# A change to a kernel

A Trainium2 kernel in Tile. Each change is traced through the code before it is run; then its result is given, and at the end why.

## The inputs

From the reference program:

~~~python
D_MODEL = 1024
BATCH = 1
SEQ = 1024
DEPTH = 2
GRID_W = 64
CTX_LEN = 256
MIX_WIDTH = D_MODEL
N_MIXERS = 4
GROUP_WIDTH = MIX_WIDTH // N_MIXERS
HEAD_DIM = 64
RWKV_HEADS = GROUP_WIDTH // HEAD_DIM
DECAY_LORA = 64
ICLR_LORA = 64
GATE_LORA = 128
READ_COLS = GATE_LORA + GROUP_WIDTH
STATE_COLS = 2 * GROUP_WIDTH + 2 * DECAY_LORA + 2 * ICLR_LORA
RWKV_COLS = READ_COLS + STATE_COLS
POOL_WINDOWS = (2, 4, 8, 16)
POOL_GROUP_DIM = GROUP_WIDTH // len(POOL_WINDOWS)
FOURIER_GROUPS = 4
FOURIER_GROUP_DIM = GROUP_WIDTH // FOURIER_GROUPS
CONV_WIDTH = 31
N_IN = RWKV_COLS + GROUP_WIDTH + GROUP_WIDTH + 2 * GROUP_WIDTH
D_FF = -(-8 * D_MODEL // (3 * 256)) * 256
RMS_EPS = 1e-6
GN_EPS = 64e-5
LN_EPS = 1e-5
POS_BASE = 10000.0
kernel_name = 'hybrid_rwkv7_pool_fnet_conformer_dit'
~~~

The reference program's inputs, by name, type and shape:

~~~text
x: float32 [1, 1024, 1024]
c: float32 [1, 1024]
ctx: float32 [1, 256, 1024]
c_ctx: float32 [1024]
w_mod: float32 [2, 1024, 6144]
b_mod: float32 [2, 6144]
norm1_g: float32 [2, 1024]
norm2_g: float32 [2, 1024]
w_in: float32 [2, 1024, 2176]
w_out: float32 [2, 1024, 1024]
rwkv_mu_prev: float32 [2, 1152]
rwkv_mu_next: float32 [2, 1152]
rwkv_w0: float32 [2, 2, 256]
rwkv_w2: float32 [2, 2, 64, 256]
rwkv_a0: float32 [2, 2, 256]
rwkv_a2: float32 [2, 2, 64, 256]
rwkv_g2: float32 [2, 128, 256]
rwkv_k_k: float32 [2, 256]
rwkv_k_a: float32 [2, 256]
rwkv_r_k: float32 [2, 4, 64]
rwkv_gn_w: float32 [2, 256]
rwkv_gn_b: float32 [2, 256]
pool_w: float32 [2, 4, 64, 64]
pool_scale: float32 [2, 256]
fourier_w: float32 [2, 256, 256]
conv_dw_w: float32 [2, 31, 256]
conv_dw_b: float32 [2, 256]
conv_ln_g: float32 [2, 256]
conv_ln_b: float32 [2, 256]
conv_pw: float32 [2, 256, 256]
ffn_w_in: float32 [2, 1024, 5632]
ffn_w_out: float32 [2, 2816, 1024]
final_norm_g: float32 [1024]
~~~

## The kernel

This version passes the check below. Parts that the changes do not touch are left out, as marked.

~~~python
import math
from contextlib import contextmanager
import numpy as np
import concourse.bass as bass
from concourse import mybir
F32 = mybir.dt.float32
F32R = mybir.dt.float32r
AF = mybir.ActivationFunctionType
ALU = mybir.AluOpType
PSUM = bass.MemoryType.PSUM
DRAM = bass.MemoryType.DRAM
L = 2
D = 1024
T = 1024
TC = 256
NK = 8
NIN = 17
G = 256
NFF = 22
GRID_W = 64
TBS = [("x", 0, 512), ("x", 512, 512), ("c", 0, 256)]
EC = math.exp(-0.5)
PASS = 1e-3 / 2.4
GAPS = 14
MLAG = 4
CLAG = (4, 1, 2)
SIDE = 0
SOLVE = 4
TAPS = 8
FPRI = 0
CPRI = 0
BPRI = 0
RPRI = 0
POOLSOLVE = 0
PREPG = 8
WRING = 3
F2 = 8
M2 = 4
T2 = 73
OUTACT = 0
POOLLO = 1
SPRI = 1000
PSLOW = 0
OLAG = 4
SIDEP = 2
MODP = 2
MK = 7
FR = 'c2'
FILL = ((2.6, 1.2, 0.9), (2.3, 1.0, 0.9))
LA = 2
NC = 14
SHP = ()
ORD = (1, 0)
EARLY = 0
RB = 1
OFILL = (1.0, 0.3, 0.8, 1.0)
LOP = (0, 2, 4)
SPV = ('11', 'T1', 'T2')
FF2 = ((0, 4), (4, 8), (8, 12), (12, 16), (16, 18), (18, 22))
POOL_W = (2, 4, 8, 16)
CB_GL, CB_R, CB_K, CB_V, CB_W, CB_A, CB_POOL, CB_FOUR, CB_CA, CB_CB = 0, 1, 3, 5, 7, 8, 9, 11, 13, 15
PV = [("n1g", 8), ("n2g", 8), ("bmod", 48), ("mup", 9), ("mun", 9), ("w0", 4), ("a0", 4), ("kk", 2), ("ka", 2),
      ("rk", 2), ("gnw", 2), ("gnb", 2), ("psc", 2), ("dwb", 2), ("lng", 2), ("lnb", 2), ("dww", 62)]
PV_OFF, _o = {}, 0
for _n, _w in PV:
    PV_OFF[_n] = _o
    _o += _w
PV_N = _o
CV = [("ident", 128), ("id64", 64), ("ones", 128), ("blk", 128), ("hs", 512), ("mask", 128), ("c64", 128), ("s64", 128), ("pinv", 2),
      ("pedge", 32), ("eps", 4), ("altcol", 2), ("tinit", 256)]
CV_OFF, _o = {}, 0
for _n, _w in CV:
    CV_OFF[_n] = _o
    _o += _w
CV_N = _o
def tile_hybrid_dit(tc, I, out, dbg=None, nlayers=L):
    nc = tc.nc
    from contextlib import ExitStack
    es = ExitStack()
    with es:
        cpool = es.enter_context(tc.tile_pool(name="cpool", bufs=1))
        big = es.enter_context(tc.tile_pool(name="big", bufs=1))
        pps = es.enter_context(tc.tile_pool(name="pps", bufs=1, space=PSUM))
        dr = es.enter_context(tc.tile_pool(name="dr", bufs=1, space=DRAM))
        K = _Kernel(tc, nc, cpool, big, pps, dr, I, out, dbg)
        K.run(nlayers)
class _Kernel:
    NB = {"t2": T2, "f2": F2, "c2": 10, "cp": 2, "m2": M2, "ps": 2, "pb": 2, "pc": 2, "pf": 2}
    NG = 6
    def __init__(s, tc, nc, cpool, big, pps, dr, I, out, dbg):
        s.tc, s.nc, s.cpool, s.big, s.pps, s.dr, s.I, s.out, s.dbg = tc, nc, cpool, big, pps, dr, I, out, dbg
        s.n = s.ngp = s.ndense = 0
        s.lo_eng = nc.vector
    def nm(s, base):
        s.n += 1
        return f"{base}{s.n}"
    def t2(s, dt=F32, tag="t2"):
        return s.big.tile([128, 512], dt, tag=tag, name=s.nm(tag + "_"), bufs=s.NB[tag])
    def f2(s, dt=F32):
        return s.t2(dt, "f2")
    def g(s):
        return s.big.tile([128, 128], F32, tag="g", name=s.nm("g_"), bufs=s.NG)
    def ps(s, tag="ps"):
        return s.pps.tile([128, 512], F32, tag=tag, name=s.nm(tag + "_"), bufs=s.NB[tag])
    def gps(s):
        s.ngp += 1
        return s.ps(("ps", "pc", "pb")[s.ngp % 3])
    def rows(s, nrow, segs, tag="t2"):
        res = [[None, None, None] for _ in range(nrow)]
        for r in res:
            if "x" in segs:
                r[0], r[1] = s.t2(tag=tag), s.t2(tag=tag)
        if "c" in segs:
            for a in range(0, nrow, 2):
                t = s.t2(tag=tag)
                for b in range(min(2, nrow - a)):
                    res[a + b][2] = t[:, b * 256:(b + 1) * 256]
        return res
    def act_row(s, segs):
        r = [None, None, None]
        for i, (seg, o, n) in enumerate(TBS):
            if seg not in segs:
                continue
            if seg == "x":
                r[i] = (s.t2(F32R), s.t2(F32R))
            else:
                t = s.t2(F32R)
                r[i] = (t[:, 0:256], t[:, 256:512])
        return r
    def mm(s, o, l, r, start, stop):
        s.nc.tensor.matmul(o, l, r, start=start, stop=stop)
    @contextmanager
    def low(s, by=40000):
        s.tc.cur_priority += by
        yield
        s.tc.cur_priority -= by
    def dump(s, name, ap, off=0):
        if s.dbg and name in s.dbg:
            w = ap.shape[-1]
            s.nc.sync.dma_start(s.dbg[name][:, off:off + w], ap)
    def lab(s, x):
        s.label = x
        if s.dbg is not None:
            s.dbg.setdefault("_labs", []).append((s.nc.cur_bb.bb.instructions[-1].name, x))
    def consts(s):
        nc = s.nc
        s.fg = s.cpool.tile([128, 8], F32, name="fg")
        s.cc = s.cpool.tile([128, 8, 2], F32, name="cc")
        nc.sync.dma_start(s.cc, s.I["cc"])
        s.sc = s.cpool.tile([128, 8, 2], F32, name="sc")
        nc.scalar.activation(s.sc, s.cc, AF.Silu)
        s.pv = [s.cpool.tile([128, PV_N], F32, name=f"pv{l}") for l in range(L)]
        cv = s.cpool.tile([128, CV_N], F32, name="cv")
        s.C = {n: cv[:, CV_OFF[n]:CV_OFF[n] + w] for n, w in CV}
        nc.sync.dma_start(cv, s.I["cv"])
        for l in range(L):
            nc.sync.dma_start(s.pv[l], s.I["pv"][l])
        nc.sync.dma_start(s.fg, s.I["fg"])
        s.mod = [s.cpool.tile([128, 2, 48], F32, name=f"mod{l}") for l in range(L)]
        s.dv = []
        for l in range(L):
            d = s.cpool.tile([128, 85], F32, name=f"dv{l}")
            t = s.cpool.tile([128, 9], F32, name=f"dvt{l}")
            nc.vector.tensor_tensor(t, s.P(l, "mup"), s.P(l, "mun"), ALU.add)
            nc.vector.tensor_scalar(d[:, 0:9], t, -1.0, 1.0, ALU.mult, ALU.add)
            nc.vector.tensor_scalar(d[:, 9:11], s.P(l, "ka"), -1.0, 1.0, ALU.mult, ALU.add)
            nc.vector.tensor_scalar(d[:, 11:13], s.P(l, "kk"), -0.5, None, ALU.mult)
            for j, (n, w) in enumerate((("w0", 4), ("a0", 4), ("ka", 2))):
                nc.vector.tensor_scalar(d[:, 13 + 4 * j:13 + 4 * j + w], s.P(l, n), 0.5, None, ALU.mult)
            nc.vector.tensor_scalar(d[:, 23:85], s.P(l, "dww"), 0.5, None, ALU.mult)
            s.dv.append(d)
        s.A = [s.cpool.tile([128, 2, 2, 8], F32, name=f"A{l}") for l in range(L)]
    def P(s, l, n, j=None):
        o = PV_OFF[n]
        w = dict(PV)[n]
        return s.pv[l][:, o:o + w] if j is None else s.pv[l][:, o + j:o + j + 1]
    def mod_tile(s, l, j, half, k, tag):
        w = s.t2(tag=tag if l or j > 1 or k < MK else "m2")
        s.nc.sync.dma_start(w, s.I["wmod"][l, 2 * j + half, k // 2][:, (k % 2) * 512:(k % 2 + 1) * 512])
        return w
    def mod_done(s, l, j, half, pt, nt):
        nc = s.nc
        o = j * 8 + half * 4
        nc.vector.tensor_tensor(
            s.mod[l][:, 0:nt, o:o + 4],
            pt[:, 0:4 * nt].rearrange("p (b t) -> p t b", t=nt),
            s.P(l, "bmod")[:, o:o + 4].unsqueeze(1).broadcast_to([128, nt, 4]), ALU.add)
        if j in (1, 4):
            ni = 0 if j == 1 else 1
            g = s.P(l, "n1g" if ni == 0 else "n2g")
            for t in range(nt):
                nc.vector.scalar_tensor_tensor(s.A[l][:, t, ni, half * 4:half * 4 + 4], s.mod[l][:, t, o:o + 4], 1.0,
                                               g[:, half * 4:half * 4 + 4], ALU.add, ALU.mult)
    def mod_pe(s, l, j, half, tag="m2"):
        nc = s.nc
        s.lab("mod")
        ps = s.ps("pf")
        for k in range(8):
            s.mm(ps[0:2, :], s.sc[:, k, :], s.mod_tile(l, j, half, k, tag), k == 0, k == 7)
            yield 2048 * PASS
        row = s.t2(tag=tag)
        nc.scalar.copy(row[0:2, :], ps[0:2, :])
        yield 0
        pt = s.ps("pf")
        for b in range(4):
            s.mm(pt[:, 2 * b:2 * b + 2], row[0:2, b * 128:(b + 1) * 128], s.C["ident"][0:2, 0:2], True, True)
        s.mod_done(l, j, half, pt, 2)
        yield 2048 * PASS
    def mod_sum(s, l, j, half, dve, lag=0, tag="t2", atag=None):
        nc = s.nc
        nt = 1 if l == L - 1 and j > 1 else 2
        acc = [s.t2(tag=atag or tag) for _ in range(nt)]
        for k in range(8):
            s.lab("mod")
            w = s.mod_tile(l, j, half, k, tag)
            for t in range(nt):
                sc = s.sc[:, k, t:t + 1]
                if dve and k:
                    nc.vector.scalar_tensor_tensor(acc[t], w, sc, acc[t], ALU.mult, ALU.add)
                elif dve:
                    nc.vector.tensor_scalar(acc[t], w, sc, None, ALU.mult)
                elif k:
                    x = s.t2(tag=tag)
                    nc.scalar.activation(x, w, AF.Copy, scale=sc)
                    nc.gpsimd.tensor_tensor(acc[t], acc[t], x, ALU.add)
                else:
                    nc.scalar.activation(acc[t], w, AF.Copy, scale=sc)
            if not dve and PSLOW:
                yield
            yield
        for _ in range(lag):
            yield 1
        s.lab("mod")
        pt = s.ps("pf")
        for b in range(4):
            for t in range(nt):
                s.mm(pt[:, nt * b + t:nt * b + t + 1], acc[t][:, b * 128:(b + 1) * 128], s.C["ones"][:, 0:1], True, True)
        s.mod_done(l, j, half, pt, nt)
    def mod_step(s):
        s.nmod += 1
        if s.nmod % MODP == 0:
            for m in list(s.mods):
                x = next(m, 0)
                if x == 0:
                    s.mods.remove(m)
                elif x is None:
                    break
    def wsplit(s, raw, tag="f2", eng=None):
        hi, lo = [s.t2(F32R, tag)[:, :raw.shape[-1]] for _ in range(2)]
        s.split(raw, hi, lo, eng)
        return hi, lo
    def wload(s, src, lo=0, hi=1024, tag="f2", eng=None, rtag="m2"):
        r = []
        for o in range(lo, hi, 512):
            w = min(512, hi - o)
            raw = s.t2(tag=rtag)[:, :w]
            s.nc.sync.dma_start(raw, src[:, o:o + w])
            hl = s.wsplit(raw, tag, eng)
            r += [tuple(x[:, i * 128:(i + 1) * 128] for x in hl) for i in range(w // 128)]
        return r
    def wload2(s, src, cb, f0):
        raw = s.t2(tag="m2")
        s.nc.sync.dma_start(raw.rearrange("p (c n) -> p c n", c=2),
                            src[cb:cb + 2, :, f0 * 128:f0 * 128 + 256].rearrange("c p n -> p c n"))
        hl = s.wsplit(raw)
        return [[tuple(x[:, (2 * c + i) * 128:(2 * c + i + 1) * 128] for x in hl) for i in range(2)] for c in range(2)]
    def gemm(s, ps, w, acts, n):
        last = len(acts) - 1
        for i, ((wh, wl), (ah, al)) in enumerate(zip(w, acts)):
            s.mm(ps[:, :n], wh, ah, i == 0, False)
            s.mm(ps[:, :n], wh, al, False, False)
            s.mm(ps[:, :n], wl, ah, False, i == last)
    def split(s, src, hi, lo, eng=None):
        s.nc.scalar.copy(hi, src)
        (eng or s.lo_eng).tensor_tensor(lo, src, hi.bitcast(F32), ALU.subtract)
    def rstd_g(s, parts, n, nch, epscol, heads, ptag, tiles):
        nc = s.nc
        w = n // 4
        lhs = s.C["blk"][:, 48:80] if heads else s.C["ones"][:, 0:32]
        if len(parts) > 2:
            ps = s.ps(ptag)
        for j, a in enumerate(parts):
            sq = tiles(j)
            nc.scalar.activation(sq[:, :n], a, AF.Square)
            if len(parts) > 2:
                for g in range(4):
                    s.mm(ps[32 * g:32 * g + 32, :w], lhs, sq[:, g * w:(g + 1) * w], j == 0, j == len(parts) - 1)
            elif j:
                nc.vector.tensor_tensor(acc[:, :n], acc[:, :n], sq[:, :n], ALU.add)
            else:
# ... lines 291 to 305 left out
    def rstd(s, *a):
        g = s.rstd_g(*a)
        while True:
            try:
                next(g)
            except StopIteration as e:
                return e.value
    def norm_r(s, h, tb, tag="ps", sq="t2"):
        return s.rstd([h[k][tb] for k in range(NK)], TBS[tb][2], D, 0, False, tag, lambda j: s.t2(tag=sq))
    def norm_tb(s, l, ni, h, tb, act, r=None):
        if r is None:
            r = s.norm_r(h, tb)
        for _ in s.norm_g(l, ni, h, tb, act, r):
            pass
    def norm_g(s, l, ni, h, tb, act, r):
        nc = s.nc
        t = 0 if TBS[tb][0] == "x" else 1
        shj = 0 if ni == 0 else 3
        for k in range(NK):
            hi, lo = act[k][tb]
            sh = s.mod[l][:, t, shj * 8 + k:shj * 8 + k + 1]
            xn = s.t2(tag="c2")[:, :lo.shape[-1]]
            nc.vector.scalar_tensor_tensor(xn, h[k][tb], s.A[l][:, t, ni, k:k + 1], r, ALU.mult, ALU.mult)
            nc.scalar.activation(hi, xn, AF.Identity, bias=sh)
            nc.vector.scalar_tensor_tensor(lo, xn, sh, hi.bitcast(F32), ALU.add, ALU.subtract)
            yield k
    def shift(s, l, cb, u, o):
        nc = s.nc
        mp, mn, c0 = s.P(l, "mup", cb), s.P(l, "mun", cb), s.dv[l][:, cb:cb + 1]
        for tb, (seg, _, n) in enumerate(TBS):
            if u[tb] is None:
                continue
            nc.scalar.activation(o[tb], u[tb], AF.Identity, scale=c0)
            nc.vector.scalar_tensor_tensor(o[tb][:, 1:n], u[tb][:, 0:n - 1], mp, o[tb][:, 1:n], ALU.mult, ALU.add)
            nc.vector.scalar_tensor_tensor(o[tb][:, 0:n - 1], u[tb][:, 1:n], mn, o[tb][:, 0:n - 1], ALU.mult, ALU.add)
        if u[0] is not None:
            nc.vector.scalar_tensor_tensor(o[1][:, 0:1], u[0][:, 511:512], mp, o[1][:, 0:1], ALU.mult, ALU.add)
            nc.vector.scalar_tensor_tensor(o[0][:, 511:512], u[1][:, 0:1], mn, o[0][:, 511:512], ALU.mult, ALU.add)
    def dense(s, l, cb, acts, segs, tag="pf"):
        w = s.wload(s.I["win"][l, cb])
        s.u = u = s.rows(1, segs)[0]
        for tb in range(3):
            if u[tb] is not None:
                yield from s.dense_tb(w, u, acts, tb, tag)
# ... lines 350 to 362 left out
    def first(s, l):
        F = _Rwkv()
        F.w = [s.wload(s.I["win"][l, cb], tag="t2" if l else "f2", rtag="m2" if l else FR) for cb in (CB_W, CB_A)]
        F.u = [s.rows(1, ("x", "c"))[0] for _ in range(2)]
        return F
    def first_tb(s, F, acts, tb):
        s.lab("first")
        for b in range(2):
            for _ in s.dense_tb(F.w[b], F.u[b], acts, tb, "pf"):
                pass
    def spill(s, rows, dst):
        for tb, (_, o, n) in enumerate(TBS):
            if rows[tb] is not None:
                s.nc.sync.dma_start(dst[:, 512 * tb:512 * tb + n], rows[tb])
    def conv1(s, l, R, acts, segs, tag):
        nc = s.nc
        R.hc = []
        for b in range(2):
# ... lines 381 to 388 left out
            d = s.dr.tile([128, 1280], F32, name=s.nm("hc"))
# ... lines 390 to 392 left out
    def rest(s, l, R, acts, segs):
# ... lines 394 to 399 left out
        for b in range(2):
            s.lab("pool1")
            yield from s.dense(l, CB_POOL + b, acts, segs)
            d = s.dr.tile([128, 1280], F32, name=s.nm("pu"))
# ... lines 404 to 418 left out
    BLOCKS = [("x", 0, 352), ("x", 352, 352), ("x", 704, 320), ("c", 0, 256)]
    def window(s, src, seg, o, m, halo, tag):
        n, base = (1024, 0) if seg == "x" else (256, 1024)
        w = s.t2(tag=tag)
        lo, hi = max(o - halo, 0), min(o + m + halo, n)
        a, b = lo - o + halo, hi - o + halo
        if a:
            s.nc.gpsimd.memset(w[:, 0:a], 0.0)
        if b < m + 2 * halo:
            s.nc.gpsimd.memset(w[:, b:m + 2 * halo], 0.0)
        s.nc.sync.dma_start(w[:, a:b], src[:, base + lo:base + hi])
        return w
    def conv2(s, l, R, segs, swB, ymix):
        nc = s.nc
        while not R.conv1:
            yield
        for seg, o, m in s.BLOCKS:
# ... lines 436 to 486 left out
    def ystore(s, k, o, y, ymix):
        s.nc.sync.dma_start(ymix[k][:, o:o + y.shape[-1]], y)
        s.dump(f"y{k}", y, o)
    def pool(s, l, R, segs, swA, ymix):
        nc = s.nc
        while not R.pool1:
            yield
        for b in range(2):
            for seg, o, m_ in s.BLOCKS:
# ... lines 496 to 499 left out
                W = m_ + 16
# ... lines 501 to 533 left out
    def four1(s, R, b, u, segs):
        nc = s.nc
        for seg in segs:
            H = 512 if seg == "x" else 128
# ... lines 538 to 543 left out
            R.eo[seg, b] = e = s.dr.tile([128, 2 * H], F32, name=s.nm("eo"))
            nc.sync.dma_start(e[:, 0:H], ev)
            nc.sync.dma_start(e[:, H:2 * H], od)
    def four2(s, R, segs, swB, ymix):
# ... lines 548 to 557 left out
        for seg in segs:
            s.lab("four2")
            n = 1024 if seg == "x" else 256
            H = n // 2
# ... lines 562 to 588 left out
            nc.sync.dma_start(altr[0:1, 0:H], s.I["alt" + seg])
            ac = 0 if seg == "x" else 1
            altcol = s.C["altcol"][:, ac:ac + 1]
            ps = s.ps("pf")
            for b in range(2):
                for ti in range(nt):
                    s.mm(ps[:, b:b + 1], z[ti][:, b * 128:(b + 1) * 128], altcol, ti == 0, False)
                s.mm(ps[:, b:b + 1], zm[0:1, b * 128:(b + 1) * 128], altcol[0:1, :], False, True)
                yield 0.2 * nt + 0.2
            pm = zm[:, 256:258]
            nc.scalar.copy(pm, ps[:, 0:2])
            cs = []
            for part in range(2):
                pb = [s.ps("pf"), s.ps("pf")]
                for ti in range(nt):
                    tab = s.t2(tag="m2")
                    nc.sync.dma_start(tab[:, :H], s.I["dft" + seg][ti][:, part * H:(part + 1) * H])
                    for b in range(2):
                        s.mm(pb[b][:, :H], z[ti][:, part * 256 + b * 128:part * 256 + (b + 1) * 128], tab[:, 0:H],
                             ti == 0, part == 1 and ti == nt - 1)
                        yield H * 4 * PASS
                for b in range(2):
                    if part == 0:
                        s.mm(pb[b][:, :H], zm[0:1, b * 128:(b + 1) * 128], altr[0:1, 0:H], False, True)
                        c_ = t_()
                        nc.scalar.copy(c_[:, :H], pb[b][:, :H])
                        cs.append(c_)
                        yield H * 4 * PASS
                        continue
                    if seg == "x":
                        y0, y1 = t_(), t_()
                    else:
                        yt = t_()
                        y0, y1 = yt[:, 0:128], yt[:, 128:256]
                    nc.vector.tensor_tensor(y0[:, 0:H], cs[b][:, :H], pb[b][:, :H], ALU.subtract)
                    nc.vector.tensor_tensor(y1[:, H - 1:0:-1], cs[b][:, 1:H], pb[b][:, 1:H], ALU.add)
                    nc.scalar.copy(y1[:, 0:1], pm[:, b:b + 1])
                    if seg == "x":
                        s.ystore(4 + b, 0, y0, ymix)
                        s.ystore(4 + b, 512, y1, ymix)
                    else:
                        s.ystore(4 + b, 1024, yt[:, 0:256], ymix)
    def shifted(s, l, cb, u, segs):
        o = s.rows(1, segs)[0]
        s.shift(l, cb, u, o)
        return o
    def rwkv1(s, l, R, first, acts, segs, segs_r, swA, ymix, start):
        nc = s.nc
        both = ("x", "c")
        R.l, R.segs_r, R.swA, R.ymix = l, segs_r, swA, ymix
        R.store, R.rings = {}, {}
        R.rows = {n: s.dr.tile([128, 2, 1280], F32, name=s.nm("rw")) for n in ("wa", "k", "kn", "r", "v")}
        R.gl = s.dr.tile([128, 1280], F32, name=s.nm("rw"))
        def weave(g):
            for _ in g:
                for a in list(late):
                    if next(a, 0) == 0:
                        late.remove(a)
                s.mod_step()
                if s.nmod % SIDEP == 0:
                    s.weave.step()
        def pr(cb, segs):
            weave(s.dense(l, cb, acts, segs, "pc"))
            return s.shifted(l, cb, s.u, segs)
        def knorm(b, k):
            for tb, (seg, _, n) in enumerate(TBS):
                s.lab("knorm")
                sq, r = s.t2(), s.t2()
                nc.scalar.activation(sq[:, :n], k[tb], AF.Square, scale=s.P(l, "kk", b))
                w = n // 4
                yield
                yield
                ps = s.ps("pb")
                for g in range(4):
                    s.mm(ps[32 * g:32 * g + 32, :w], s.C["blk"][:, 48:80], sq[:, g * w:(g + 1) * w], True, True)
                nc.scalar.activation(r[:, :w], ps[:, :w], AF.Sqrt)
                nc.vector.tensor_scalar(r[:, :w], r[:, :w], 1e-12, None, ALU.max)
                nc.vector.reciprocal(r[:, :w], r[:, :w])
                yield
                yield
                yield
                ps = s.ps("pb")
                for g in range(4):
                    s.mm(ps[:, g * w:(g + 1) * w], s.C["hs"][:, g * 128:(g + 1) * 128], r[:, :w], True, True)
                nc.vector.scalar_tensor_tensor(sq[:, :n], k[tb], s.dv[l][:, 11 + b:12 + b], ps[:, :n], ALU.mult, ALU.mult)
                nc.sync.dma_start(R.rows["kn"][:, b, 512 * tb:512 * tb + n], sq[:, :n])
        late = []
        s.mods, s.nmod = [] if l else [s.mod_sum(l, j, half, half, 4) for j in range(2, 6) for half in range(2)], 0
        for b, u in enumerate(first.u):
            o = s.shifted(l, (CB_W, CB_A)[b], u, both)
            if b == 0:
                for a in o:
                    nc.scalar.activation(a, a, AF.Tanh)
            s.spill(o, R.rows["wa"][:, b, :])
        start()
        weave(s.conv1(l, R, acts, segs, "pc"))
        for b in range(2):
            s.lab("rwkvproj")
            k = pr(CB_K + b, both)
            s.spill(k, R.rows["k"][:, b, :])
            late.append(knorm(b, k))
        for b in range(2):
            s.spill(pr(CB_R + b, segs_r), R.rows["r"][:, b, :])
        assert not late
        R.smask = s.t2()
        nc.gpsimd.memset(R.smask, 1.0)
        nc.gpsimd.memset(R.smask.rearrange("p (c t) -> p c t", t=64)[:, :, 0:1], 0.0)
    def rwkv2(s, R, fill):
        hss = [("c", i) for i in range(2)] + [("x", i) for i in range(8)]
        N = len(hss)
        F = [s.stage(R, *h) for h in hss]
        W = s.weave
        W.filler = fill
        tx = {}
        for it in range(-3, N):
            while it == -1 and not R.rest2:
                W.fill(1.0)
            if it == -1 and POOLLO:
                s.lo_eng = s.nc.gpsimd
            ch = iter(())
            if it >= 0:
                if it + 1 < N:
                    s.states(R, F[it + 1])
                ch = s.chain(R, F[it], F[it + 1] if it + 1 < N else None)
            for g in range(GAPS):
                if g == 0:
                    if 0 <= it + 1 < N:
                        if it == -1:
                            s.states(R, F[0])
                            for h in range(2):
                                s.nc.gpsimd.memset(F[0].VS[h][64 * h:64 * h + 64, :], 0.0)
                        tb_ = W.start(s.front_b(R, F[it + 1]), -BPRI)
                    if it >= 1 and F[it - 1].rd:
                        W.start(s.finish(R, F[it - 1]), RPRI)
                if g == GAPS // 2 and 0 <= it + 2 < N:
                    F[it + 2].v = s.slices(R, "v", F[it + 2], "v")
                if g == max(PREPG - 8, 0) and it + 3 < N:
                    s.loads(R, F[it + 3])
                if g == PREPG and it + 3 < N:
                    tp = W.start(s.prep(R, F[it + 3]))
                if g == (PREPG + 8) % 16:
                    j = it + 2 + (PREPG < 8)
                    if 0 <= j < N:
                        tx[j] = W.start(s.inner(R, F[j]))
                with s.low(-CPRI):
                    W.next(ch, None)
                W.step()
                W.fill(FILL[R.l][min(max(it + 2, 0), 2)])
            for _ in ch:
                pass
            for t in (tb_ if 0 <= it + 1 < N else None, tx.get(it + 2), tp if it + 3 < N else None):
                W.drain(t)
        s.lo_eng = s.nc.vector
        if F[-1].rd:
            W.start(s.finish(R, F[-1]))
        while W.live:
            W.step()
            W.fill(FILL[R.l][2])
    def rg(s, R, name, depth, tag="t2"):
        ring = R.rings.setdefault(name, [[], 0])
        if len(ring[0]) < depth:
            ring[0].append(s.t2(tag=tag))
        ring[1] += 1
        return ring[0][(ring[1] - 1) % depth]
    def stage(s, R, seg, i):
        F = _Rwkv()
        F.seg, F.i, F.ne = seg, i, (2 if seg == "c" else 8)
        F.e = [i, F.ne - 1 - i]
        F.off = 1024 if seg == "c" else 0
        F.rd = seg in R.segs_r
        return F
    def slices(s, R, name, F, ring):
        v = s.rg(R, ring, 1).rearrange("q (b d t) -> q b d t", b=2, d=2)
        for d in range(2):
            o = F.off + 128 * F.e[d]
            s.nc.sync.dma_start(v[:, :, d, :], R.rows[name][:, :, o:o + 128])
        return v
    def loads(s, R, F):
        F.wa, F.k, F.kn = [s.slices(R, n, F, n) for n in ("wa", "k", "kn")]
        if F.rd:
            F.r = s.slices(R, "r", F, "r")
    @staticmethod
    def nat(v, b, d, rev=True):
        return v[:, b, d, ::-1] if d and rev else v[:, b, d, :]
    def prep(s, R, F):
        nc = s.nc
        l = R.l
        rd, nat = F.rd, s.nat
        dp = lambda t_: t_.rearrange("q (d p t) -> q d p t", d=2, p=2)
        s.lab(f"rprep.{F.seg}{F.i}")
        sg, av = s.rg(R, "sg", 1), s.rg(R, "av", 1)
        for d in range(2):
            s.lab(f"rprep.{F.seg}{F.i}")
            ps = s.ps()
            for j, wt in enumerate((R.swA[0][:, 256:512], R.swA[1][:, 0:256])):
                for p in range(2):
                    o = (2 * j + p) * 128
                    s.mm(ps[:, o:o + 128], wt[64 * d:64 * d + 64, p * 128:(p + 1) * 128], nat(F.wa, j, d)[64 * d:64 * d + 64, :], True, True)
            for j, (dst, bias) in enumerate(((sg, 13), (av, 17))):
                for p in range(2):
                    o, b = (2 * j + p) * 128, bias + 2 * d + p
                    nc.scalar.activation(dp(dst)[:, d, p, :], ps[:, o:o + 128], AF.Tanh, scale=0.5, bias=s.dv[l][:, b:b + 1])
            if d == 0:
                yield
        for dst in (sg, av):
            nc.gpsimd.tensor_scalar(dst, dst, 1.0, 1.0, ALU.mult, ALU.add)
        yield
        s.lab(f"rprep.{F.seg}{F.i}")
        iP, Pt, kd = s.rg(R, "iP", 1), s.rg(R, "Pt", 1), sg
        F.Pt = Pt
        nc.vector.tensor_tensor_scan(iP, R.smask, sg, 0.0, ALU.mult, ALU.add)
        nc.scalar.activation(Pt, iP, AF.Exp, scale=-0.5 * EC)
        nc.scalar.activation(iP, iP, AF.Exp, scale=0.5 * EC)
        F.PC = s.big.tile([128, 8], F32, tag="pcs", name=s.nm("pcs"), bufs=5)
        nc.gpsimd.tensor_scalar(F.PC, Pt.rearrange("q (u t) -> q u t", t=64)[:, :, 63], 1.0, 0.0, ALU.mult, ALU.add)
        for p in range(2):
            nc.scalar.activation(dp(kd)[:, :, p, :], dp(av)[:, :, p, :], AF.Identity, scale=s.dv[l][:, 21 + p:22 + p], bias=s.dv[l][:, 9 + p:10 + p])
        yield
        F.KR = [s.rg(R, f"KR{d}", 4) for d in range(2)]
        F.BK = BK = [s.rg(R, f"BK{d}", 1) for d in range(2)]
        for d in range(2):
            s.lab(f"rprep.{F.seg}{F.i}")
            KRv = F.KR[d].rearrange("q (c p j t) -> q c p j t", c=2, p=2, j=2)
            for p in range(2):
                kn = nat(F.kn, p, d)
                nc.vector.tensor_tensor(dp(kd)[:, d, p, :], dp(kd)[:, d, p, :], nat(F.k, p, d), ALU.mult)
                nc.gpsimd.tensor_tensor(dp(av)[:, d, p, :], dp(av)[:, d, p, :], kn, ALU.mult)
                k2, P2 = [a.rearrange("q (c t) -> q c t", c=2) for a in (kn, dp(Pt)[:, d, p, :])]
                nc.vector.scalar_tensor_tensor(KRv[:, :, p, 0, 1:64], k2[:, :, 1:64], -2.0, P2[:, :, 0:63], ALU.mult, ALU.mult)
                nc.gpsimd.tensor_scalar(KRv[:, :, p, 0, 0:1], k2[:, :, 0:1], -2.0, 0.0, ALU.mult, ALU.add)
                if rd:
                    nc.vector.tensor_tensor(KRv[:, :, p, 1, :], nat(F.r, p, d).rearrange("q (c t) -> q c t", c=2), P2, ALU.mult)
            BKv = BK[d].rearrange("q (c p j t) -> q p c j t", c=2, p=2, j=2)
            cv = lambda t_: t_.rearrange("q (d p c t) -> q d p c t", d=2, p=2, c=2)[:, d]
            for h in range(2):
                rows = slice(64 * h, 64 * h + 64)
# ... lines 825 to 828 left out
        if rd:
# ... lines 830 to 832 left out
            R.store["k", F.seg, F.i] = s.dr.tile([128, 512], F32, name=s.nm("ks"))
# ... lines 834 to 839 left out
    def inner(s, R, F):
        nc = s.nc
        BK = F.BK
        N = 128 if F.rd else 64
        F.W = [[s.rg(R, f"W{h}{d}", WRING) for d in range(2)] for h in range(2)]
        Ad = s.dr.tile([2, 2, 4, 2, 32, 32], F32, name=s.nm("Ad"))
        for d in range(2):
            for h in range(2):
# ... lines 848 to 852 left out
                W = F.W[h][d].rearrange("q (u n) -> q u n", n=128)
# ... lines 854 to 877 left out
        U = s.g()
        def at(t, o, *dims):
            return bass.AP(t.tensor, t.offset + o, [t.ap[0], *dims])
        for a in range(2):
            e, x = (nc.vector, nc.gpsimd)[a], As[a][:, :]
            D = lambda o, *dims: at(x, 16 * a + o, [132, 4], *dims)
# ... lines 884 to 891 left out
        T_ = Tt[:, :]
# ... lines 893 to 910 left out
        Td = s.dr.tile([2, 8, 2, 32, 32], F32, name=s.nm("Td"))
# ... lines 912 to 919 left out
    def states(s, R, F):
        F.VS, F.UV = [[s.rg(R, f"{n}{h}", 2) for h in range(2)] for n in ("VS", "UV")]
# ... lines 922 to 983 left out
    def chain(s, R, F, nxt):
        nc = s.nc
        own = [slice(0, 64), slice(64, 128)]
        PH = [(p, h) for p in range(2) for h in range(2)]
# ... lines 988 to 991 left out
        for c in range(2):
            wu = lambda p: (c * 2 + p) * 128
            G_ = [None, None]
            for step in range(4):
                for d in range(2):
# ... lines 997 to 999 left out
                    VSn, co = (F.VS, ut(0) + 128) if c == 0 else (nxt.VS if nxt else None, d * 256)
                    if (step == 2 and not VSn) or (step == 3 and not F.rd):
                        continue
                    ps = s.ps("pc")
# ... lines 1004 to 1033 left out
    def finish(s, R, F):
# ... lines 1035 to 1039 left out
        if F.i < F.ne // 2:
            R.store["y", F.seg, F.i] = s.dr.tile([128, 512], F32, name=s.nm("yb"))
# ... lines 1042 to 1078 left out
        lab()
        for d in range(2):
            for p in range(2):
                nc.vector.tensor_tensor(dp(ks)[:, d, p, :], dp(ps)[:, d, p, :], v_[:, p, d, :], ALU.mult)
        nc.vector.tensor_tensor(y, y, ks, ALU.add)
        ps = s.ps("pb")
        for d in range(2):
            for p in range(2):
                s.mm(dp(ps)[:, d, p, :], R.swA[0][:, p * 128:(p + 1) * 128], gl[:, d, :], True, True)
        yield
        lab()
        nc.vector.tensor_tensor(y, y, ps, ALU.mult)
        for d in range(2):
            to = F.off + 128 * F.e[d]
            for p in range(2):
                nc.sync.dma_start(R.ymix[p][:, to:to + 128], dp(y)[:, d, p, :])
                s.dump(f"y{p}", dp(y)[:, d, p, :], to)
        if F.seg == "c":
            R.ctx = True
    def run(s, nlayers):
        nc = s.nc
        s.consts()
        h = s.rows(NK, ("x", "c"))
        pos = s.t2()
        nc.sync.dma_start(pos[:, 0:320], s.I["pos"])
        def load(tb, k):
            seg, o, n = TBS[tb]
            nc.sync.dma_start(h[k][tb], s.I["xT"][:, k, 512 * tb:512 * tb + n])
            if seg == "c":
                return
            hv = h[k][tb].rearrange("p (r c) -> p r c", c=GRID_W)
            if k < 4:
                r0 = k * 16 + o // 64
                pe = pos[:, r0:r0 + 8].unsqueeze(2).broadcast_to([128, 8, 64])
            else:
                pe = pos[:, k * 64 - 192:k * 64 - 128].unsqueeze(1).broadcast_to([128, 8, 64])
            nc.vector.tensor_tensor(hv, hv, pe, ALU.add)
        mods = [s.mod_pe(0, 1, 0, "t2"), s.mod_sum(0, 1, 1, True, tag="t2"), s.mod_pe(0, 0, 0, "t2"), s.mod_sum(0, 0, 1, False, tag="t2")]
        for k in range(NK):
            for g in mods:
                next(g)
        for k in range(NK):
            load(0, k)
        s.lab("norm1")
        r = [s.norm_r(h, 0, sq="c2")]
        first = s.first(0)
        for g in mods:
            for _ in g:
                pass
        s.lab("norm1")
        for tb in (1, 2):
            for k in range(NK):
                load(tb, k)
        acts = [s.act_row(("x", "c")) for _ in range(NK)]
        for tb in range(3):
            s.lab("norm1")
            s.norm_tb(0, 0, h, tb, acts, r[tb])
            if not tb:
                r += [s.norm_r(h, tb, "pc", "c2") for tb in (1, 2)]
            s.first_tb(first, acts, tb)
        for l in range(nlayers):
            last = l == L - 1
            segs = ("x",) if last else ("x", "c")
            tbs = [tb for tb in range(3) if TBS[tb][0] in segs]
            swA, swB = [s.t2(), s.t2()], [s.t2(), s.t2()]
            ymix = [s.dr.tile([128, 1280], F32, name=s.nm("ymix")) for k in range(NK)]
            ho = [s.dr.tile([128, 1280], F32, name=s.nm("ho")) for k in range(NK)]
            hd = [s.dr.tile([128, 1280], F32, name=s.nm("hd")) for _ in range(NK)]
            def start(h=h):
                for i in range(2):
                    nc.sync.dma_start(swA[i], s.I["swA"][l][:, i * 512:(i + 1) * 512])
                    nc.sync.dma_start(swB[i], s.I["swB"][l][:, i * 512:(i + 1) * 512])
                for tb in tbs:
                    for k in range(NK):
                        n = TBS[tb][2]
                        nc.sync.dma_start(hd[k][:, 512 * tb:512 * tb + n], h[k][tb])
            hid = [s.dr.tile([128, 1280], F32, name=s.nm("hid")) for _ in range(NFF)]
            h2, acts2 = [[None] * 3 for _ in range(NK)], [[None] * 3 for _ in range(NK)]
            if True:
                s.lab("rwkvproj")
                R = _Rwkv()
                R.conv1 = R.pool1 = R.rest2 = R.sided = R.ctx = False
                def fill():
                    for x in s.rest(l, R, acts, segs):
                        s.mod_step()
                        yield x
                    assert not s.mods
                    R.rest2 = True
                    yield from s.four2(R, segs, swB, ymix)
                    while not R.sided or not (last or R.ctx):
                        yield None
                    for tb in tbs[::-1]:
                        yield from s.outp(l, tb, hd, ho, ymix)
                    if not last:
                        yield from norm2c()
                        for f in range(NC):
                            yield from s.ffn1_ctx(l, f, [a[2] for a in acts2], hid[f])
                def norm2c():
                    for _ in range(2):
                        yield
                    s.lab("norm2")
                    hc = s.rows(NK, ("c",))
                    for k in range(NK):
                        h2[k][2] = hc[k][2]
                        nc.sync.dma_start(hc[k][2], ho[k][:, 1024:1280])
                    yield
                    r = yield from s.rstd_g([h2[k][2] for k in range(NK)], 256, D, 0, False, "ps", lambda j: s.t2())
                    for k in range(NK):
                        acts2[k][2] = s.act_row(("c",))[2]
                    for _ in s.norm_g(l, 1, h2, 2, acts2, r):
                        if _ % 2:
                            yield
                def side():
                    yield from s.conv2(l, R, segs, swB, ymix)
                    yield from s.pool(l, R, segs, swA, ymix)
                    while len(s.weave.tails):
                        yield
                    R.sided = True
                s.weave = _Weave(s, None)
                s.weave.start(side(), SIDE)
                s.rwkv1(l, R, first, acts, ("x", "c") if not last else ("x",), segs, swA, ymix, start)
                s.rwkv2(R, fill())
            h, acts = h2, acts2
            ws = []
            s.lab("outproj")
            ya = [None] * 2
            for tb in range(2):
                ya[tb] = []
                for k in range(2):
                    y = s.t2()
                    nc.sync.dma_start(y, ymix[k][:, 512 * tb:512 * tb + 512])
                    ya[tb].append((s.t2(F32R), s.t2(F32R)))
                    s.split(y, *ya[tb][k])
                    s.weave.fill(OFILL[0])
                if not ws:
                    for cb in range(0, NK, 2):
                        ws += s.wload2(s.I["wout"][l], cb, 0)
                        s.weave.fill(OFILL[0])
            wg = s.ffn1_weights(l, not last)
            B = {n: [None] * 4 for n in ("11", "21", "22", "T1", "T2", "T3", "T4")}
            pr = s.ffn1_acts(l, h, B)
            for tb in range(2):
                s.lab("outproj")
                for cb in range(NK):
                    h[cb][tb] = s.t2()
                    nc.sync.dma_start(h[cb][tb], ho[cb][:, 512 * tb:512 * tb + 512])
                    s.resid(l, 2, cb, tb, ws[cb], ya[tb], h)
                    nc.sync.dma_start(ho[cb][:, 512 * tb:512 * tb + 512], h[cb][tb])
                    s.weave.fill(OFILL[1])
                    s.lab("outproj")
                if not tb:
                    for _ in range(ORD[l]):
                        next(pr)
            s.mods = [] if last else [s.mod_sum(l + 1, j, half, True, 0, "m2", "cp") for j in range(6) for half in range(2)]
            s.nmod = 0
            s.ffn1(l, wg, pr, B, [a[2] for a in acts], hid)
            for k in range(NK):
                for tb in tbs:
                    n = TBS[tb][2]
                    if n == 512:
                        h[k][tb] = s.t2()
                    elif k % 2 == 0:
                        t = s.t2()
                        h[k][tb], h[k + 1][tb] = t[:, 0:256], t[:, 256:512]
                    nc.sync.dma_start(h[k][tb], ho[k][:, 512 * tb:512 * tb + n])
            for f0, f1 in FF2:
                s.lab("ffn2")
                hr = [s.act_row(segs) for f in range(f0, f1)]
                for f in range(f0, f1):
                    for tb in tbs:
                        n = TBS[tb][2]
                        x = s.t2(tag="c2")[:, :n]
                        nc.sync.dma_start(x, hid[f][:, 512 * tb:512 * tb + n])
                        s.split(x, *hr[f - f0][tb], nc.gpsimd)
                ws = []
                for cb in range(NK):
                    w = s.t2(tag="m2")[:, :(f1 - f0) * 128]
                    nc.sync.dma_start(w, s.I["ffout"][l][cb, :, f0 * 128:f1 * 128])
                    hl = s.wsplit(w, "f2" if f1 < NFF or cb < 4 else "t2")
                    w = [tuple(x[:, i * 128:(i + 1) * 128] for x in hl) for i in range(f1 - f0)]
                    if f1 < NFF:
# ... lines 1260 to 1263 left out
                    else:
                        ws.append(w)
            while s.mods:
                s.mod_step1()
            order = [2, 0, 1] if not last else tbs
# ... lines 1269 to 1284 left out
    def ffn1_acts(s, l, h, B):
        nc = s.nc
        X = [[None] * 2 for _ in range(NK)]
        def sp(n, k, x):
            B[n][k] = hl = s.t2(F32R), s.t2(F32R)
            nc.scalar.copy(hl[0], x)
            (nc.vector if n in SPV else nc.gpsimd).tensor_tensor(hl[1], x, hl[0].bitcast(F32), ALU.subtract)
        r = []
        for tb in range(2):
            while len(r) <= (1 if RB else tb):
                s.lab("norm2")
                r.append(s.norm_r(h, len(r), "ps", "t2"))
# ... lines 1297 to 1313 left out
        for k in range(4):
            for n, o, a, b in (("T1", X[k][0], X[k][1], X[k][0]), ("T3", X[k][1], X[k + 4][1], X[k][1]),
# ... lines 1316 to 1319 left out
                s.lab("norm2")
        while s.weave.filler is not None:
            s.weave.fill(1e9)
        yield
    def ffn1_weights(s, l, ctx):
        nc = s.nc
        def load(f):
            r = []
            for o, q in ((0, 0), (NFF, 0), (NFF, 1), (0, 1)):
                t = s.t2(tag="c2")
                nc.sync.dma_start(t, s.I["ffin"][l, o + f][:, q * 512:(q + 1) * 512])
                r.append(t)
            return r
        def sp(x):
            hi, lo = s.t2(F32R, "f2"), s.t2(F32R, "f2")
            nc.scalar.copy(hi, x)
            s.nw += 1
            (nc.gpsimd if s.nw % 7 in LOP else nc.vector).tensor_tensor(lo, x, hi.bitcast(F32), ALU.subtract)
            return hi, lo
        s.nw = 0
        nxt = load(0)
        for f in range(NFF):
# ... lines 1342 to 1350 left out
            yield sp(a12)
            if ctx and f >= NC:
                yield sp(a21)
            nc.gpsimd.tensor_tensor(a11, a11, a21, ALU.subtract)
# ... lines 1355 to 1358 left out
    def ffn1(s, l, wg, acts, B, bc, hid):
        nc = s.nc
        q = []
        def take():
            while len(q) <= LA:
                w = next(wg, None)
                if w is None:
                    break
                q.append(w)
            return q.pop(0)
        def prod(w, b):
            ps = s.gps()
            part(ps, w, b, True, True)
            return ps
        def part(ps, w, b, start, stop):
            wh, wl = w
            for k in range(4):
                c = slice(k * 128, (k + 1) * 128)
                s.mm(ps, wh[:, c], b[k][0], start and k == 0, False)
                s.mm(ps, wh[:, c], b[k][1], False, False)
                s.mm(ps, wl[:, c], b[k][0], False, stop and k == 3)
        tt = nc.vector.tensor_tensor
        def have(n):
            while B[n][3] is None:
                next(acts)
        for f in range(NFF):
            s.lab("ffn")
            ctx = bc[0] is not None and f >= NC
            w = take()
            if not f:
# ... lines 1389 to 1460 left out
    def mod_step1(s):
        while s.mods:
            if next(s.mods[0], 0) == 0:
                s.mods.pop(0)
            else:
                break
    def outp(s, l, tb, hi_, ho, ymix):
        nc = s.nc
        seg, _, n = TBS[tb]
        t, ks = (0, range(2, NK)) if seg == "x" else (1, range(NK))
        s.lab("outp")
        acts = []
        for k in ks:
            y = s.t2()[:, :n]
            nc.sync.dma_start(y, ymix[k][:, 512 * tb:512 * tb + n])
            if seg == "c":
                a = s.t2(F32R, "c2")
                a = a[:, 0:256], a[:, 256:512]
            else:
                a = s.t2(F32R, "c2"), s.t2(F32R, "c2" if k < 6 else "cp")
            s.split(y, *a)
            acts.append(a)
            yield 0.1
        for _ in range(OLAG):
            yield None
        for cb in range(NK):
            s.lab("outp")
            w = s.wload(s.I["wout"][l, cb], ks[0] * 128)
            r = s.t2()[:, :n]
            nc.sync.dma_start(r, hi_[cb][:, 512 * tb:512 * tb + n])
            ps = s.ps("pf")
            for i, ((wh, wl), (ah, al)) in enumerate(zip(w, acts)):
                s.mm(ps[:, :n], wh, ah, i == 0, False)
                s.mm(ps[:, :n], wh, al, False, False)
                s.mm(ps[:, :n], wl, ah, False, i == len(acts) - 1)
                if i == len(acts) - 1:
                    gate = s.mod[l][:, t, 16 + cb:17 + cb]
                    if OUTACT:
                        q = s.t2()[:, :n]
                        nc.scalar.activation(q, ps[:, :n], AF.Copy, scale=gate)
                        nc.gpsimd.tensor_tensor(r, q, r, ALU.add)
                    else:
                        nc.vector.scalar_tensor_tensor(r, ps[:, :n], gate, r, ALU.mult, ALU.add)
                    nc.sync.dma_start(ho[cb][:, 512 * tb:512 * tb + n], r)
                if i % 2:
                    yield n * 6 * PASS
    def final(s, h, tb):
        nc = s.nc
        r = s.norm_r(h, tb)
        for k in range(NK):
            y = s.t2()
            nc.vector.scalar_tensor_tensor(y, h[k][tb], s.fg[:, k:k + 1], r, ALU.mult, ALU.mult)
            nc.sync.dma_start(s.out[:, k, 512 * tb:512 * tb + 512], y)
    def resid(s, l, gj, cb, tb, w, acts, h):
        seg, _, n = TBS[tb]
        t = 0 if seg == "x" else 1
        ps = s.gps()
        s.gemm(ps, w, acts, n)
        s.nc.vector.scalar_tensor_tensor(h[cb][tb], ps[:, :n], s.mod[l][:, t, gj * 8 + cb:gj * 8 + cb + 1],
                                         h[cb][tb], ALU.mult, ALU.add)
class _Rwkv:
    pass
class _Weave:
    def __init__(s, k, fill):
        s.k, s.live, s.labs, s.prio, s.tails, s.filler, s.owed = k, [], {}, {}, [], fill, 0.0
    def next(s, g, end):
        s.k.lab(s.labs.get(g, s.k.label))
        with s.k.low(s.prio.get(g, 0)):
            r = next(g, end)
        s.labs[g] = s.k.label
        if r is end and g in s.tails:
            s.tails.remove(g)
        return r
    def start(s, g, prio=0, tail=False):
        s.live.append(g)
        if tail:
            s.tails.append(g)
        s.prio[g] = prio
        return g
    def step(s):
        for g in list(s.live):
            if s.next(g, s) is s:
                s.live.remove(g)
    def drain(s, g):
        while g in s.live:
            if s.next(g, s) is s:
                s.live.remove(g)
    def fill(s, cost):
        s.owed += cost
        while s.filler is not None and s.owed > 0:
            with s.k.low(FPRI):
                c = s.next(s.filler, s)
            if c is s:
                s.filler = None
            elif c is None:
                s.owed = 0.0
                break
            else:
                s.owed -= c
def _chan(a):
    a = np.asarray(a)
    c = a.shape[-1]
    return np.moveaxis(a.reshape(a.shape[:-1] + (c // 128, 128)), -1, 0)
def _const_arrays():
    cv = np.zeros((128, CV_N), np.float32)
    def put(n, a):
        cv[:, CV_OFF[n]:CV_OFF[n] + a.shape[1]] = a
# ... lines 1568 to 1591 left out
    def enc(p):
        a = np.arange(p, dtype=np.float32)[:, None] * om[None, :].astype(np.float32)
        return np.concatenate([np.sin(a), np.cos(a)], axis=-1).astype(np.float32)
# ... lines 1595 to 1616 left out
    for seg, n in (("x", T), ("c", TC)):
        H = n // 2
# ... lines 1619 to 1632 left out
def _pack(i):
    i = {k: np.asarray(v) for k, v in i.items()}
    A = _const_arrays()
# ... lines 1636 to 1638 left out
    def wt(w):
        l, k, c = w.shape
        return w.reshape(l, k // 128, 128, c // 128, 128).transpose(0, 3, 2, 1, 4).reshape(l, c // 128, 128, k)
# ... lines 1642 to 1647 left out
    G_ = lambda n: np.moveaxis(_chan(i[n]), 1, 0)
# ... lines 1649 to 1666 left out
def kernel(**inputs):
# ... lines 1668 to 1672 left out
    for name, a in _pack(inputs).items():
        arrays[f"in_{name}"] = a
        I[name] = nc.dram_tensor(f"in_{name}", a.shape, mybir.dt.from_np(a.dtype), kind="ExternalInput").ap()
    out = nc.dram_tensor("out_0", (128, NK, T), F32, kind="ExternalOutput").ap()
# ... lines 1677 to 1682 left out
~~~

## The check

Each version is built for the chip and then run in the instruction-level simulator with its race detector on. The run must end, and the outputs must be finite and agree with the reference within bounds. A version can fail by a data race, a semaphore race, a deadlock, NaN or inf, wrong values, a read of memory that it has not written, or a refusal by the build. The simulator fills memory that was never written with NaN and refuses most reads of bytes that still belong to an earlier tile. Tile gives a tile its slot at its first write; tiles of one tag take their slots in the order in which the code first writes them, while other ready work may be reordered; a deadlock over slots is found when the kernel is built. The race detector takes semaphore waits and drains, with what follows from them, as order. Queue order serves between TensorE's matmuls and transposes, except in the row-tile case below; on another engine it does not order a compute instruction's write after an earlier compute instruction's read, whatever the distance. It also counts as data races, when nothing orders them, two engines on one PSUM bank and 32-partition quadrant, reads included; two matmuls from different row tiles of one tiling mode into one bank and quadrant; and two Pool instructions in which different Q7 cores both read or both write the same 16 partitions, the cores being counted from each operand's start partition. A wait on an engine's compute instruction covers its earlier compute instructions. Most reads of SBUF or PSUM bytes last written under another tensor's name are refused, padding included.

## Change 1, to the kernel above

~~~diff
--- before.py
+++ after.py
@@ -44,6 +44,10 @@
 OLAG = 4
 SIDEP = 2
 MODP = 2
+MODPE = ((3, 1),)
+MODJ = 6
+MODD = ()
+MODP2 = 2
 MK = 7
 FR = 'c2'
 FILL = ((2.6, 1.2, 0.9), (2.3, 1.0, 0.9))
@@ -200,7 +204,7 @@
             yield 2048 * PASS
         row = s.t2(tag=tag)
         nc.scalar.copy(row[0:2, :], ps[0:2, :])
-        yield 0
+        yield 1
         pt = s.ps("pf")
         for b in range(4):
             s.mm(pt[:, 2 * b:2 * b + 2], row[0:2, b * 128:(b + 1) * 128], s.C["ident"][0:2, 0:2], True, True)
@@ -673,7 +677,9 @@
                 nc.vector.scalar_tensor_tensor(sq[:, :n], k[tb], s.dv[l][:, 11 + b:12 + b], ps[:, :n], ALU.mult, ALU.mult)
                 nc.sync.dma_start(R.rows["kn"][:, b, 512 * tb:512 * tb + n], sq[:, :n])
         late = []
-        s.mods, s.nmod = [] if l else [s.mod_sum(l, j, half, half, 4) for j in range(2, 6) for half in range(2)], 0
+        s.mods, s.nmod = [] if l else [s.mod_pe(l, j, half, "t2") if (j, half) in MODPE else s.mod_sum(l, j, half, half, 4)
+                                       for j in range(2, MODJ) for half in range(2)], 0
+        s.mods2 = [] if l else [s.mod_sum(l, j, half, (j, half) in MODD, 4) for j in range(MODJ, 6) for half in range(2)]
         for b, u in enumerate(first.u):
             o = s.shifted(l, (CB_W, CB_A)[b], u, both)
             if b == 0:
@@ -734,6 +740,9 @@
                     W.next(ch, None)
                 W.step()
                 W.fill(FILL[R.l][min(max(it + 2, 0), 2)])
+                if it >= -1 and g % MODP2 == 0:
+                    s.nmod = -1
+                    s.mod_step()
             for _ in ch:
                 pass
             for t in (tb_ if 0 <= it + 1 < N else None, tx.get(it + 2), tp if it + 3 < N else None):
@@ -1163,12 +1172,15 @@
                         s.mod_step()
                         yield x
                     assert not s.mods
+                    s.mods = s.mods2
                     R.rest2 = True
                     yield from s.four2(R, segs, swB, ymix)
                     while not R.sided or not (last or R.ctx):
                         yield None
                     for tb in tbs[::-1]:
                         yield from s.outp(l, tb, hd, ho, ymix)
+                    while s.mods:
+                        yield None
                     if not last:
                         yield from norm2c()
                         for f in range(NC):
~~~

### Trace

1. Hunks in order.
- Constants: `MODPE = ((3, 1),)`, `MODJ = 6`, `MODD = ()`, `MODP2 = 2`.
- `mod_pe`: `yield 0` becomes `yield 1`; touches the protocol with `mod_step`.
- `rwkv1`: at l = 0 the generator for (j, half) = (3, 1) becomes `mod_pe(0, 3, 1, "t2")`; touches PSUM tag "pf" (bufs 2), tag "t2", `s.mod[0]`. New list `s.mods2`.
- `rwkv2`: extra `mod_step` on even g from it = -1.
- `fill`: `s.mods = s.mods2`; new loop `while s.mods: yield None`.

2. `s.mods2` loops over `range(6, 6)`, so it is `[]` in both layers. `range(2, MODJ)` keeps the eight generators (2,0), (2,1), (3,0), (3,1), (4,0), (4,1), (5,0), (5,1). After `s.mods = s.mods2` the new `while` exits at once.

3. The `rwkv2` hunk. At `it == -1` the loop `while it == -1 and not R.rest2: W.fill(1.0)` runs before any g, and `R.rest2 = True` follows `assert not s.mods` and the new assignment. Each added call sets nmod to -1, increments to 0, and iterates over an empty list. No instruction is emitted. `s.nmod` is otherwise used in `weave`, which ended with `rwkv1`, and `run` resets it with `s.nmod = 0`. This hunk is inert.

4. `yield 1`. `mod_step` removes a generator on `x == 0`, so the old value would have dropped `mod_pe` before the transposing matmuls; the new one keeps it. In `run` the prologue uses `next(g)` and `for _ in g: pass`, which ignore values, so layer 0's prologue is unchanged.

5. How `mod_step` paces the list. Every second call walks `list(s.mods)`; `None` breaks, 0 removes, anything else goes on to the next generator. `mod_sum` with `PSLOW = 0` yields `None` eight times, `1` four times, and ends on the 13th `next`. Number the active calls:
- (2,0): `None` on 1 to 8, lag on 9 to 12, `pt` allocated and finished on 13.
- (2,1): first reached on 9, `None` on 9 to 16, lag 17 to 20, ends 21.
- (3,0): `None` on 17 to 24, lag 25 to 28, ends 29.
- (3,1), `mod_pe`: first reached on 25. It never yields `None`: matmuls k = 0 to 7 on calls 25 to 32, copy on 33, `pt` and `mod_done` on 34, removal on 35.
- (4,0): reached on 25 as well, since `mod_pe` yields `2048 * PASS` = 0.85; `None` on 25 to 32, ends 37.
The list drains eight active calls earlier than before, so `assert not s.mods` still holds.

6. Operands of `mod_pe(0, 3, 1)`. `lhsT = s.sc[:, k, :]` is [128, 2] fp32 in SBUF, written in `consts` by the Silu. `rhs` is a [128, 512] tile; `mod_tile` picks `tag` because `j > 1`, and its DMA fills all 512 columns from `wmod[0, 7, k // 2]`. Output `ps[0:2, :]` is 512 fp32, one bank. `row[0:2, :]` is written by the copy before the four matmuls read it. `pt[:, 0:8]` is written in four single groups with `start` True; by the Trainium skill, PSUM — Partial Sum Buffer, `first_mm` clears bits and leaves data, so earlier columns survive. Column `2 * b + t` matches `"p (b t) -> p t b"` with nt = 2. `o = 28`, so `mod[0][:, 0:2, 28:32]` is written, the columns `norm_g` reads at `shj * 8 + k` = 28 to 31. Values and coverage equal those of the replaced `mod_sum`.

7. The new lifetime. `ps = s.ps("pf")` is first written on call 25 and last read by `nc.scalar.copy(row[0:2, :], ps[0:2, :])` on call 33. One of two "pf" slots is held over nine active calls, that is 17 `mod_step` calls. The replaced `mod_sum` took and released `pt` inside a single call. Who else takes "pf" in that window?

8. (3,0) takes `pt` on call 29. It needs the second slot; its matmuls and `mod_done` come in the same call and depend on `acc`, not on `ps`. With the second slot free it is taken and released. `mod_pe`'s own `pt` on 34 comes after the copy on 33. Among the mod generators two slots suffice.

9. The GEMMs woven around the window. In `rwkv1`, `s.conv1(l, R, acts, segs, "pc")` and `s.dense(l, cb, acts, segs, "pc")` use "pc", and `knorm` uses "pb". In `rest`, `s.dense(l, CB_POOL + b, acts, segs)` takes the default "pf". Which phase holds calls 25 to 33, i.e. `mod_step` calls 50 to 66? `rwkv1` weaves `conv1` (blocks CA and CB, four column blocks), two k blocks and two r blocks: eight dense blocks of three token blocks, 24 `dense_tb` runs. Two yields per run give 48 steps, three give 72.
The bodies of `dense_tb`, `conv1`, `conv2`, `pool` and part of `rest` are left out, so the yield count and the side generator's PSUM tags are not known.

10. Suppose the window overlaps "pf" users. `dense` walks `for tb in range(3)` with `yield from`, one token block after another, so a dense run holds one accumulator at a time as far as printed. The worst case is call 29: `ps` of `mod_pe` in slot A, a dense accumulator open in slot B, and `pt` of (3,0) asking for a third. Its first write must wait for a release. Does a release depend on `pt`? The copy of `ps` needs matmuls k = 4 to 7 and their DMAs, which read `s.sc` and `wmod` tiles of tag "t2"; none reads `pt` or `mod[0][:, :, 24:28]`. The dense accumulator depends on `acts` and weights only. The ordering rule binds first writes within one tag; the continuing matmuls into `ps` are not first writes and count as other ready work that may move ahead. A later dense tile queues behind `pt` and does not block it. No cycle forms among printed "pf" users.

11. A cross-tag cycle through "t2"? The tiles `w` for k = 5 to 7 and `row` are first written in code order behind other "t2" tiles. Through that order, a cycle needs an earlier "t2" tile whose first write waits on a stalled "pf" tile, such as `u` from a "pf" dense run begun after `pt`. That needs slot B unreleased, yet B's holder was opened before `pt` and completes from `acts` and `f2` weights, freeing B for `pt`. The chain resolves. Demand on the 73 slots: `mod_pe` holds one weight tile and `row`, against two `acc` plus `w` before; (4,0) now overlaps it as it formerly overlapped the lag of (3,1). Peak use does not grow visibly.

12. Accumulation bits. Matmuls into other banks run between k steps; `start=True` clears only its own bank, and live PSUM tiles are padded to a bank each. The group in `ps` stays intact, and the copy follows k = 7 through Tile's dependency on `ps`.

13. Weighing. Three hunks are inert, and the arithmetic of the swapped generator checks out. The riskiest new access is the long-held `ps = s.ps("pf")`; it is released by `nc.scalar.copy(row[0:2, :], ps[0:2, :])`, which depends on no later "pf" tile, while the printed weave uses "pc". A slot deadlock through unprinted "pf" users remains the possible fault; none is certain. The version should pass.

Verdict before the run: it passes the check (chance of passing: 80 in 100).

### Result

The version passed the check.

## Why change 1 passed

A near version read memory that it had not written, or went out of bounds:

~~~text
RuntimeError: Attempt to read data for sbuf tensor mod0_78 (id: 12) accessed memory that's uninitialized
~~~

From that version to this one:

~~~diff
--- before.py
+++ after.py
@@ -205,5 +205,5 @@
         row = s.t2(tag=tag)
         nc.scalar.copy(row[0:2, :], ps[0:2, :])
-        yield 0
+        yield 1
         pt = s.ps("pf")
         for b in range(4):
~~~

The weak place is the handshake between `mod_pe` and `mod_step`. Before the change `mod_pe` was driven, in the printed lines, only by `next(g)` and `for _ in g: pass` in `run`, which ignore yielded values, so `yield 0` did no harm. The change puts `mod_pe(0, 3, 1, "t2")` into `s.mods`, where `x = next(m, 0)` followed by `if x == 0: s.mods.remove(m)` takes a 0 for the end of the generator. With `yield 1` the generator stays listed, and the next active call emits the four matmuls into `pt` and `mod_done`, which writes `s.mod[0][:, 0:2, 28:32]` (`o = 3 * 8 + 1 * 4 = 28`).

The near version keeps `yield 0`. The generator is dropped after `nc.scalar.copy(row[0:2, :], ps[0:2, :])`, `mod_done` is never traced, and `assert not s.mods` still holds. The message names `mod0_78` as read while uninitialized; it names no instruction, but the reader is likely `norm_g` with `ni = 1`, whose `sh` is column `3 * 8 + k`, 28 to 31 for k = 4 to 7. The deciding rule comes from the code: 0 means finished. On a chip those shifts would be stale SBUF bytes (not run).

The trace in hindsight. The forecast was right. Steps 4 and 6 decided it: step 4 saw that `x == 0` would drop `mod_pe` before `mod_done`, and step 6 named columns 28 to 31 and their reader. One count is false: step 13 calls three hunks inert, but of the five hunks only two are, those in `rwkv2` and `fill`. The constants hunk sets `MODPE`, the `rwkv1` hunk swaps the generator, and the near version fails without the `yield 1` hunk. Step 13 ranked the long-held "pf" tile as the riskiest access, while the near version's run points at `yield 1`. Steps 9 to 11 rested on left-out lines (`dense_tb`, `conv1`, `conv2`, `pool`, `rest`) and a guessed yield count. The pass settles that no slot deadlock over "pf" or "t2" arises in the build and that `assert not s.mods` holds.

To carry over. When a generator is handed to a different driver, check each value it yields against that driver's end test, and list the writes that stand after any yield the driver could take for the end.
